# A change to a kernel

A Trainium2 kernel in raw Bass. Each change is traced through the code before it is run; then its result is given, and at the end why.

## The inputs

From the reference program:

~~~python
D_MODEL = 1024
BATCH = 1
SEQ = 1024
DEPTH = 1
DEC_BATCH = 8
DEC_SEQ = 8
PAST_LEN = 8192
PAGE_SIZE = 128
EPS = 1e-6
CONV_W = 4
LRU_WIDTH = D_MODEL
LRU_BLOCKS = 16
LRU_BLOCK = LRU_WIDTH // LRU_BLOCKS
LRU_C = 8.0
GLA_HEADS = 4
GLA_DK = D_MODEL // (2 * GLA_HEADS)
GLA_DV = D_MODEL // GLA_HEADS
GLA_RANK = 16
GLA_TAU = 16.0
GLA_CHUNK = 64
SSD_HEADS = 16
SSD_HEADDIM = D_MODEL // SSD_HEADS
SSD_WIDTH = SSD_HEADS * SSD_HEADDIM
SSD_GROUPS = 2
SSD_STATE = 64
SSD_CHUNK = 64
SSD_CONV_CH = SSD_WIDTH + 2 * SSD_GROUPS * SSD_STATE
MEM_TOKENS = 256
XA_HEADS = 4
XA_HD = D_MODEL // XA_HEADS
D_FF = 256 * (-(-(8 * D_MODEL) // (3 * 256)))
N_BRANCH = 3
IN_SIZES = (LRU_WIDTH, LRU_WIDTH,
            GLA_HEADS * GLA_DK, GLA_HEADS * GLA_DK, GLA_HEADS * GLA_DV, GLA_HEADS * GLA_DV, GLA_RANK,
            SSD_WIDTH, SSD_CONV_CH, SSD_HEADS,
            N_BRANCH * D_MODEL)
N_IN = sum(IN_SIZES)
kernel_name = 'hybrid_lru_gla_ssd_decoder_step'
~~~

The reference program's inputs, by name, type and shape:

~~~text
x_prompt: float32 [1, 1024, 1024]
x_sample: float32 [8, 8, 1024]
mem_prompt: float32 [1, 256, 1024]
state_lru_h: float32 [1, 8, 1024]
state_lru_conv: float32 [1, 8, 3, 1024]
state_gla_S: float32 [1, 8, 4, 128, 256]
state_ssd_h: float32 [1, 8, 16, 64, 64]
state_ssd_conv: float32 [1, 8, 3, 1280]
cache_mem_k: float32 [1, 8, 256, 4, 256]
cache_mem_v: float32 [1, 8, 256, 4, 256]
norm_mix: float32 [1, 1024]
w_in: float32 [1, 1024, 10528]
lru_conv_w: float32 [1, 4, 1024]
lru_conv_b: float32 [1, 1024]
lru_wa: float32 [1, 16, 64, 64]
lru_ba: float32 [1, 1024]
lru_wx: float32 [1, 16, 64, 64]
lru_bx: float32 [1, 1024]
lru_lambda: float32 [1, 1024]
w_lru_out: float32 [1, 1024, 1024]
gla_w_alpha: float32 [1, 16, 512]
gla_b_alpha: float32 [1, 512]
gla_norm: float32 [1, 256]
w_gla_out: float32 [1, 1024, 1024]
ssd_conv_w: float32 [1, 4, 1280]
ssd_conv_b: float32 [1, 1280]
ssd_dt_bias: float32 [1, 16]
ssd_a_log: float32 [1, 16]
ssd_d: float32 [1, 16]
ssd_norm: float32 [1, 1024]
w_ssd_out: float32 [1, 1024, 1024]
w_mix_out: float32 [1, 1024, 1024]
norm_xattn: float32 [1, 1024]
norm_mem: float32 [1, 1024]
w_xq: float32 [1, 1024, 1024]
w_xk: float32 [1, 1024, 1024]
w_xv: float32 [1, 1024, 1024]
w_xo: float32 [1, 1024, 1024]
norm_ffn: float32 [1, 1024]
w_ffn_gate: float32 [1, 1024, 2816]
w_ffn_up: float32 [1, 1024, 2816]
w_ffn_down: float32 [1, 2816, 1024]
norm_final: float32 [1024]
~~~

## The kernel

This version passes the check below. Parts that the changes do not touch are left out, as marked.

~~~python
from contextlib import ExitStack
import concourse.bass as bass
from concourse import mybir
F32 = mybir.dt.float32
F32R = mybir.dt.float32r
ALU = mybir.AluOpType
ACT = mybir.ActivationFunctionType
AX_X = mybir.AxisListType.X
P = 128
D = 1024
DT = D // P
LP = 1024
NB = 8
LS = 8
TS = NB * LS
T = LP + TS
TT = LP // P
GROUPS = [(0, 384), (384, 384), (768, 320)]
EPS = 1e-6
CW = 4
HIST = CW - 1
GH, DK, DV, GCH = 4, 128, 256, 64
SH, HD, NS = 16, 64, 64
SCC = D + 4 * NS
# ... lines 25 to 30 stand in the diff
WT = 1152
SLOTS = 3
GELU_C = 0.7978845608028654
C_LX, C_LG, C_Q, C_K, C_V, C_R, C_LOW = 0, 1024, 2048, 2560, 3072, 4096, 5120
C_Z, C_XBC, C_DT, C_GATE = 5136, 6160, 7440, 7456
R_CONV, R_H0, R_CW, R_CB, R_BA, R_BX, R_LAM = 0, 24, 32, 36, 37, 38, 39
R_NMIX, R_NX, R_NFFN, R_NFIN, R_NMEM, R_NSSD, R_GLA, NROW = 40, 41, 42, 43, 44, 45, 46, 47
Q_CONV, Q_CW, Q_CB, QROW = 0, 24, 28, 29
def gap_parts(b, tiles, gaps):
    parts, steps = {}, 3 * DT
    todo = [(t, g) for t in tiles for g in range(len(GROUPS))]
    at = 0
    for gap, n in gaps:
        parts[gap] = []
        while n:
            m = min(n, steps - at)
            parts[gap].append((f"og{b}_{todo[0][0]}", *todo[0], at, at + m))
            at, n = at + m, n - m
            if at == steps:
                at = 0
# ... lines 51 to 65 left out
for _b in range(NB):
# ... lines 67 to 72 left out
def plan():
# ... lines 74 to 80 left out
    def banks(name, n=len(GROUPS)):
        jobs.extend(f"{name}:{g}" for g in range(n))
# ... lines 83 to 170 left out
    for t in range(DT):
        use([("xv", t * P)], f"mv{t}", n=1)
        if t == 1:
            banks("kt1", 2)
        if t == 3:
            banks("vt0", 2)
    banks("vt1", 2)
    for t in range(DT):
        use([("xq", t * P)], f"xq{t}")
# ... lines 180 to 190 stand in the diff
    for c in range(FC + 1):
        for i in range(2 if c < FC else 0):
            use([("fg", (2 * c + i) * P)], f"fg{c}_{i}")
            use([("fu", (2 * c + i) * P)], f"fu{c}_{i}")
        for i in range(2 if c else 0):
            use([("fd", (c - 1, i))], *(f"fd{c - 1}_{t}" for t in range(4 * i, 4 * i + 4)))
    for c in range(TT + 1):
        banks(f"yt{c}", 2)
# ... lines 199 to 213 left out
def build(nc, ins, outs):
    I, O = ins, outs
    ctx = ExitStack()
    with ctx:
        def sb(name, shape, dt=F32):
            return ctx.enter_context(nc.sbuf_tensor(name, shape, dt))
        def sem(name):
            return ctx.enter_context(nc.semaphore(name))
# ... lines 222 to 228 stand in the diff
        Hh = at("Hh", [P, DT, T], F32R, 0)
        Hl = at("Hl", [P, DT, T], F32R, HALF)
        Yh = at("Yh", [P, DT, T], F32R, 2 * HALF)
        Yl = at("Yl", [P, DT, T], F32R, 3 * HALF)
        YA = at("YA", [P, 2 * DT, T], F32, 2 * HALF)
        X = at("X", [P, DT, T], F32, 2 * HALF)
        XT = at("XT", [P, 2, TT + 1, P], F32, 3 * HALF + 24 * D)
        MNh = at("MNh", [P, DT, M], F32R, 3 * HALF)
        MNl = at("MNl", [P, DT, M], F32R, 3 * HALF + 4 * DT * M)
        KM = at("KM", [P, 2, D], F32, 3 * HALF + 8 * DT * M)
# ... lines 239 to 245 stand in the diff
        ident = sb("ident", [P, P])
        ones = sb("ones", [P, P])
        m_le = sb("m_le", [P, P])
        m_gt = sb("m_gt", [P, P])
        m_ch = sb("m_ch", [P, P])
        s_le = sb("s_le", [TS, TS])
        s_gt = sb("s_gt", [TS, TS])
        seqcol = sb("seqcol", [TS, NB])
        seqm = sb("seqm", [P, NB, TS], mybir.dt.bfloat16)
# ... lines 255 to 261 stand in the diff
        CQ = at("CQ", [P, CT, 27], F32, SMALL + 4 * (NPQ + 39 * DT))
        SG = at("SG", [P, 2, GROUPS[0][1]], F32, SMALL)
        NSC = sb("NSC", [P, DT])
        LAM = sb("LAM", [P, 4, DT])
        EPSC = sb("EPSC", [P, 1])
        ST = sb("ST", [P, 48])
        def wk(i, n=WT, off=0):
            return WK[:, i * WT + off:i * WT + off + n]
        PS = ctx.enter_context(nc.psum_tensor("PS", [P, RING, 512], F32))
        PM = ctx.enter_context(nc.psum_tensor("PM", [P, 2, 512], F32))
# ... lines 272 to 301 left out
        def XDT(q):
# ... lines 303 to 305 left out
            if g == 0:
                return Yhf[0:TS, :, LP:T].rearrange("p (k a) d -> p k a d", a=2)
            return pairs(wk(5, 512)) if c < TT else pairs(wk(1, 512)[0:TS])
        def XW(q):
            c, g = divmod(q, 2)
            if g == 0:
                return Yhf[:, 4:8, c * P:(c + 1) * P]
            return wk(5, 512, 512).rearrange("p (k w) -> p k w", k=4)
# ... lines 314 to 327 stand in the diff
            return wk(1)[:, 0:T] if t % 2 == 0 else YA[:, min(t + 2, DT - 1)]
        def GB(t):
            return wk(5)[:, 0:T] if t % 2 == 0 else YA[:, t + 1] if t + 1 < DT else wk(0)[:, 0:T]
        def x_rows(c):
            return I["x_prompt"][0, c * P:(c + 1) * P] if c < TT else I["x_sample"].rearrange("b l f -> (b l) f")
        GAIN = wk(7, D)
        merged = nc.dram_tensor("merged", (3, DT, P, T), F32, kind="Internal").ap()
        gates = nc.dram_tensor("gates", (2, DT, P, T), F32, kind="Internal").ap()
# ... lines 336 to 342 left out
        w_loaded = [sem(f"w_loaded{i}") for i in range(SLOTS)]
# ... lines 344 to 355 left out
        def ready(eng, name):
            i, n = JOB[name]
            eng.wait_ge(ps_ready[i], n + 1)
        def read(eng, name):
            i, n = JOB[name]
            eng.wait_ge(ps_free[i], n + 1)
        def free_bank(eng, name):
            i, n = JOB[name]
            if n:
                eng.wait_ge(ps_free[i], n)
# ... lines 366 to 384 left out
        def bank(name):
            return PS[:, JOB[name][0]]
        def done(ins, name):
            ins.then_inc(ps_ready[JOB[name][0]], 1)
        def freed(ins, name):
            ins.then_inc(ps_free[JOB[name][0]], 1)
        n_stores = [0]
        sems = {}
        def S(name):
            if name not in sems:
                sems[name] = sem(name)
            return sems[name]
        def seqs(ap):
            return ap[:, LP:T].rearrange("p (b l) -> p b l", b=NB)
        def bc(ap, n):
            return ap.unsqueeze(2).broadcast_to([ap.shape[0], ap.shape[1], n])
# ... lines 401 to 404 left out
        def _(sp):
# ... lines 406 to 408 left out
            def first_vectors():
                sp.wait_ge(packs_zero, 2)
                for row, name, n in ((R_CW, "lru_conv_w", CW), (R_CB, "lru_conv_b", 1), (R_BA, "lru_ba", 1),
# ... lines 412 to 415 left out
                    sp.dma_start(wk(0)[row:row + n, 0:D], src).then_inc(packs, 16)
                sp.dma_start(wk(0)[R_NFIN:R_NFIN + 1, 0:D], I["norm_final"].unsqueeze(0)).then_inc(packs, 16)
                sp.dma_start(wk(0)[R_CONV:R_CONV + NB * HIST, 0:D],
                              I["state_lru_conv"][0].rearrange("b k f -> (b k) f")).then_inc(packs, 16)
                sp.dma_start(wk(0)[R_H0:R_H0 + NB, 0:D], I["state_lru_h"][0]).then_inc(packs, 16)
                sp.dma_start(wk(0)[R_GLA:R_GLA + 1, 0:GH * DK], I["gla_b_alpha"]).then_inc(packs, 16)
                sp.dma_start(wk(0)[R_GLA:R_GLA + 1, GH * DK:GH * DK + DV], I["gla_norm"]).then_inc(packs, 16)
                pq = WK[:, WT:WT + SCC]
                sp.dma_start(pq[Q_CONV:Q_CONV + NB * HIST],
                              I["state_ssd_conv"][0].rearrange("b k f -> (b k) f")).then_inc(packs, 16)
                sp.dma_start(pq[Q_CW:Q_CW + CW], I["ssd_conv_w"][0]).then_inc(packs, 16)
                sp.dma_start(pq[Q_CB:Q_CB + 1], I["ssd_conv_b"]).then_inc(packs, 16)
                for i, name in enumerate(("lru_wa", "lru_wx")):
                    blocks = I[name][0].rearrange("(t two) i j -> two i t j", two=2)
                    for h in range(2):
                        sp.dma_start(YA[64 * h:64 * h + 64, DT:2 * DT, i * P + 64 * h:i * P + 64 * h + 64],
                                      blocks[h]).then_inc(S("wax"), 16)
# ... lines 433 to 443 stand in the diff
                    dst = Wr[:, n % SLOTS].rearrange("p (k a) m -> p k (a m)", k=2)
                    sp.dma_start(dst, tile.rearrange("(k p) m -> p k m", p=P)).then_inc(w_loaded[n % SLOTS], 16)
                elif kind == "lowdt":
                    for i, start in enumerate((C_LOW, C_DT)):
                        tile = I["w_in"][0, :, start:start + 64]
                        ins = sp.dma_start(Wr[:, n % SLOTS, :, 64 * i:64 * i + 64], tile.rearrange("(k p) m -> p k m", p=P))
                        ins.then_inc(w_loaded[n % SLOTS] if i else S("dt_in"), 16)
                else:
                    tile = I[src[kind]][0, :, col:col + P]
                    sp.dma_start(Wr[:, n % SLOTS], tile.rearrange("(k p) m -> p k m", p=P)).then_inc(w_loaded[n % SLOTS], 16)
        @block.gpsimd
        def _(pool):
            chain = [0]
            def link(ins):
                chain[0] += 1
                ins.then_inc(masks, 1)
                pool.wait_ge(masks, chain[0])
# ... lines 461 to 488 left out
            def split_to(end):
                for n in range(splits[0], min(end, NW)):
                    pool.wait_ge(w_loaded[n % SLOTS], 16 * (n // SLOTS + 1))
                    if WLIST[n][0] == "lowdt":
                        pool.wait_ge(S("dt_in"), 16)
                    if WLIST[n][0] not in ("xk", "xv"):
                        pool.tensor_copy(Wh[:, n % SLOTS], Wr[:, n % SLOTS]).then_inc(w_hi, 1)
# ... lines 496 to 541 left out
        def _(pe):
            def project_group(name, w, g, Rh, Rl, last=True):
                t0, n = GROUPS[g]
                free_bank(pe, f"{name}:{g}")
                for k in range(DT):
                    for i, (L, R) in enumerate(((Wh, Rh), (Wh, Rl), (Wl, Rh))):
                        mm = pe.matmul(bank(f"{name}:{g}")[:, 0:n], L[:, w % SLOTS, k, :], R[:, k, t0:t0 + n],
                                       start=(k == 0 and i == 0), stop=(last and k == DT - 1 and i == 2),
                                       skip_group_check=not last)
# ... lines 551 to 599 left out
            def turn(out, in_, n):
                return pe.transpose(out, in_, ident[0:n, 0:n])
# ... lines 602 to 677 left out
            for h in range(GH):
# ... lines 679 to 711 left out
                def outer(c):
                    if h or c:
                        pe.wait_ge(S("s_upd"), 16 * h + c)
                    pe.matmul(PM[:, 0, 0:256], KEt[0:64, c, :], V[0:64, c, :], start=True, stop=True).then_inc(S("ds"), 1)
# ... lines 716 to 720 left out
                for c in range(TT):
# ... lines 722 to 733 left out
                    pe.matmul(out[0:64, 0:DV], QT[:, c * P:c * P + 64], St(2 * c), start=False, stop=True,
                              skip_group_check=True).then_inc(S("inter"), 1)
                    pe.wait_ge(S("s_upd"), 16 * h + c + 1)
                    done(pe.matmul(out[64:128, 0:DV], QT[:, c * P + 64:c * P + 128], St(2 * c + 1), start=False, stop=True,
                                   skip_group_check=True), f"{name}:0")
# ... lines 739 to 744 left out
                for p in range(NB // 2):
# ... lines 746 to 756 left out
                    if p == 0:
                        read(pe, f"{name}:1")
                        free_bank(pe, f"{name}:0")
                        pe.matmul(bank(f"{name}:0")[0:n, 0:DV], att(c)[0:n, 0:n], V[0:n, c, :], start=True, stop=False,
                                  skip_group_check=True)
# ... lines 762 to 803 left out
            def sums(c):
# ... lines 805 to 821 left out
                if c < TT:
                    pe.matmul(PM[:, 0, 32:48], ones[:], da, start=True, stop=True).then_inc(S("cb0"), 1)
# ... lines 824 to 828 left out
                c_dot_b(1).then_inc(S("sums"), 1)
# ... lines 830 to 1022 left out
            def turn_probs(c):
                n = P if c < TT else TS
                name = f"xp{c}"
                pe.wait_ge(S("x_p"), c + 1)
                for k in range(DT):
                    if k % 4 == 0:
                        free_bank(pe, f"{name}:{k // 4}")
                    mm = turn(bank(f"{name}:{k // 4}")[:, k % 4 * P:k % 4 * P + n], Pr(c)[0:n, k * P:(k + 1) * P], n)
                    if k % 4 == 3:
                        done(mm, f"{name}:{k // 4}")
            def attend(c):
                name = f"xv{c}"
                for k in range(DT):
                    if k % 4 == 0:
                        read(pe, f"xp{c}:{k // 4}")
                        free_bank(pe, f"{name}:{k // 4}")
                    for m in range(2):
                        mm = pe.matmul(bank(f"{name}:{k // 4}")[:, k % 4 * P:(k % 4 + 1) * P],
                                       MV[:, m, k * P:(k + 1) * P], PrT(c)[:, k // 2 * 2 + m, :],
# ... lines 1042 to 1109 stand in the diff
            for c in range(FC + 1):
                if c < FC:
                    if c == 0:
                        project_by_tile(("fg0_0", "fu0_0"), FIRST_W["fg", 0], ("nrm_lo", DT))
                    for i in range(1 if c == 0 else 0, 2):
                        for kind in ("fg", "fu"):
                            project(f"{kind}{c}_{i}", FIRST_W[kind, (2 * c + i) * P], Hh, Hl)
                if c:
# ... lines 1118 to 1148 left out
        def _(act):
            chain = [0]
            def link(ins):
                chain[0] += 1
                ins.then_inc(act_chain, 1)
                act.wait_ge(act_chain, chain[0])
# ... lines 1155 to 1191 left out
            def out_jobs(b):
# ... lines 1193 to 1200 left out
                if b > 0:
# ... lines 1202 to 1204 left out
                    for t in range(DT):
                        act.wait_ge(S(f"m_get{t % 2}"), 32 * ((b - 1) * DT // 2 + t // 2 + 1))
                        act.activation(wk(t % 2)[:, 0:T], wk(t % 2)[:, 0:T], ACT.Tanh, scale=0.5).then_inc(S("og_th"), 1)
# ... lines 1208 to 1229 left out
                for k in range(DT):
# ... lines 1231 to 1234 left out
                    act.activation(Hh[:, k], MI(k), ACT.Copy).then_inc(S("mi_hi"), 1)
# ... lines 1236 to 1238 left out
            for c in range(3):
                act.dma_start(XS(c), x_rows(c)).then_inc(S(f"x_in{c}"), 16)
                if c == 0:
                    act.dma_start(GAIN, I["norm_mix"].broadcast_to([P, D])).then_inc(S("gain_in"), 16)
# ... lines 1243 to 1249 left out
            def roots_x(c):
# ... lines 1251 to 1255 left out
                act.activation(ST[0:n, c:c + 1], ST[0:n, c:c + 1], ACT.Sqrt, bias=EPSC[0:n],
                               scale=1.0 / D).then_inc(S("x_std"), 1)
# ... lines 1258 to 1266 left out
            act.activation(LAM[:, 0], LAM[:, 0], ACT.Exp, scale=-1.0).then_inc(S("act_step"), 1)
# ... lines 1268 to 1287 left out
            for t in range(DT):
# ... lines 1289 to 1295 left out
                act.activation(wk(2)[:, 0:T], wk(2)[:, 0:T], ACT.Exp, bias=NSC[:, t:t + 1],
                               scale=NSC[:, t:t + 1]).then_inc(S("a"), 1)
                all_groups(f"li{t}", wk(4), ACT.Tanh, bias=SC[:, t, 2:3], scale=0.5)
                act.wait_ge(S("g_inner"), t + 1)
                act.activation(wk(6)[:, 0:T], wk(6)[:, 0:T], ACT.Tanh, scale=GELU_C).then_inc(S("g_tanh"), 1)
                act.wait_ge(S("u_var"), t + 1)
                act.activation(wk(3)[:, 0:T], wk(3)[:, 0:T], ACT.Sqrt, scale=0.25).then_inc(S("u_mult"), 1)
# ... lines 1303 to 1327 left out
            def load_alpha(h):
                if h >= 2:
                    ready(act, f"ga{h - 2}:2")
                act.dma_start(CB[0:16].rearrange("p k c -> p (k c)")[:, h % 2 * P:h % 2 * P + P],
                              I["gla_w_alpha"][0, :, h * P:(h + 1) * P]).then_inc(S(f"wal{h % 2}"), 16)
# ... lines 1333 to 1342 left out
            for h in range(GH):
# ... lines 1344 to 1350 left out
                for g, (t0, n) in enumerate(GROUPS):
                    ready(act, f"{name}:{g}")
                    act.activation(A[0][:, t0:t0 + n], bank(f"{name}:{g}")[:, 0:n], ACT.Abs,
                                   bias=PV[:, h, R_GLA:R_GLA + 1])
                    freed(act.activation(A[1][:, t0:t0 + n], bank(f"{name}:{g}")[:, 0:n], ACT.Relu,
                                         bias=LAM[:, 3, h:h + 1], scale=-1.0), f"{name}:{g}")
# ... lines 1357 to 1359 left out
                act.activation(A[0], A[0], ACT.Ln, bias=1.0).then_inc(S("gl_ln"), 1)
# ... lines 1361 to 1365 left out
                act.activation(A[3], A[1], ACT.Exp, scale=1.0 / 16).then_inc(S("gl_exp"), 1)
                act.wait_ge(S("gl_d"), h + 1)
                act.activation(A[0], A[0], ACT.Exp, scale=-1.0 / 16).then_inc(S("gl_ed"), 1)
# ... lines 1369 to 1376 left out
                for b in range(3):
                    act.dma_start(Sb(b), I["state_gla_S"][0, b, h]).then_inc(S(f"sb_in{b}"), 16)
# ... lines 1379 to 1457 left out
            def put_turned(name, dst, scratch, t, signal):
# ... lines 1459 to 1462 left out
                act.dma_start(scratch[LP:T, t * P:(t + 1) * P], dst[0:TS, 8]).then_inc(S(signal), 16)
# ... lines 1464 to 1472 left out
            for t in range(CT):
# ... lines 1474 to 1487 left out
                act.activation(wk(5)[:, 0:T], wk(4)[:, 0:T], ACT.Tanh, scale=0.5).then_inc(S("s_th"), 1)
# ... lines 1489 to 1545 left out
            def exp_sums(c):
                n = P if c < TT else TS
                m = 16 if c < TT else 128
                act.wait_ge(S("sums"), c + 1)
                act.activation(EC(c)[0:n], PM[0:n, 0, 0:32], ACT.Exp)
                act.activation(EL(c), PM[:, 0, 32:32 + m], ACT.Exp).then_inc(S("sc_exp"), 1)
# ... lines 1552 to 1560 left out
            def roots_y(q):
# ... lines 1562 to 1565 left out
                act.activation(st, st, ACT.Sqrt, bias=EPSC[0:n], scale=1.0 / 512).then_inc(S("y_std"), 1)
            def hi_y(q):
# ... lines 1568 to 1570 left out
                for k in range(4):
                    ins = act.activation(Yh[:, 4 * g + k, c * P:c * P + n], PM[:, 1, k * P:k * P + n], ACT.Copy,
                                         scale=PV[:, 4 * g + k, R_NSSD:R_NSSD + 1])
# ... lines 1574 to 1627 left out
            act.activation(YI[1][0:TS], PM[0:TS, 1, :], ACT.Copy).then_inc(S("act_step"), 1)
# ... lines 1629 to 1650 left out
            act.dma_start(MV, I["mem_prompt"][0].rearrange("(m p) f -> p m f", p=P)).then_inc(S("mem_in"), 16)
# ... lines 1652 to 1659 left out
            def roots(name):
                for g, (t0, n) in enumerate(GROUPS):
                    ready(act, f"{name}:{g}")
                    freed(act.activation(SQ[:, t0:t0 + n], bank(f"{name}:{g}")[:, 0:n], ACT.Sqrt, bias=EPSC[:],
                                         scale=1.0 / D), f"{name}:{g}")
# ... lines 1665 to 1682 left out
            def hi_weights(n):
                act.wait_ge(w_loaded[n % SLOTS], 16 * (n // SLOTS + 1))
                act.wait_ge(w_hi, n)
                act.activation(Wh[:, n % SLOTS], Wr[:, n % SLOTS], ACT.Copy).then_inc(w_hi, 1)
# ... lines 1687 to 1723 left out
            def probs(c):
                n = P if c < TT else TS
                name = f"xs{c}"
                act.wait_ge(S("x_max"), c + 1)
                if 2 <= c < TT:
                    ready(act, f"xp{c - 2}:1")
                for h in range(XH):
                    ins = act.activation(Pr(c)[0:n, h * M:(h + 1) * M],
                                         bank(f"{name}:{h // 2}")[0:n, h % 2 * M:(h % 2 + 1) * M], ACT.Exp, bias=ST[0:n, 32 + 4 * (c % 2) + h:33 + 4 * (c % 2) + h],
                                         scale=XD ** -0.5,
                                         accum_out=ST[0:n, 40 + 4 * (c % 2) + h:41 + 4 * (c % 2) + h])
                    if h % 2:
                        freed(ins, f"{name}:{h // 2}")
            def turned_probs(c):
                n = P if c < TT else TS
                name = f"xp{c}"
                if 2 <= c < TT:
                    ready(act, f"xv{c - 2}:1")
                for a in range(2):
                    ready(act, f"{name}:{a}")
                    freed(act.activation(PrT(c)[:, 4 * a:4 * a + 4, 0:n],
                                         bank(f"{name}:{a}").rearrange("p (k t) -> p k t", k=4)[:, :, 0:n], ACT.Copy),
                          f"{name}:{a}")
            def outputs(c):
                n = P if c < TT else TS
                name = f"xv{c}" if c < TT else "xw"
                for a in range(2):
                    ready(act, f"{name}:{a}")
# ... lines 1752 to 1787 stand in the diff
                square(1, t)
            roots("fn")
            for k in range(DT):
                act.wait_ge(S("nrm_t"), k + 1)
                act.activation(Hh[:, k], wk(4 + k % 2)[:, 0:T], ACT.Copy).then_inc(S("nrm_hi"), 1)
            for c in range(FC):
                for i in range(2):
# ... lines 1795 to 1816 left out
            for c in range(TT + 1):
# ... lines 1818 to 1821 left out
                for a in range(2):
                    ready(act, f"{name}:{a}")
                    freed(act.activation(wk(c % 2)[0:n, 512 * a:512 * a + 512], bank(f"{name}:{a}")[0:n], ACT.Copy,
                                         scale=ST[0:n, c:c + 1]), f"{name}:{a}")
# ... lines 1826 to 1833 left out
        def _(dve):
            chain = [0]
            def link(ins):
                chain[0] += 1
                ins.then_inc(dve_chain, 1)
                dve.wait_ge(dve_chain, chain[0])
            def stt(out, in0, scalar, in1, op0, op1):
                return dve.scalar_tensor_tensor(out=out, in0=in0, scalar=scalar, in1=in1, op0=op0, op1=op1)
            MUL, ADD, SUB = ALU.mult, ALU.add, ALU.subtract
            def lo_sum(k):
                dve.wait_ge(S("mi_hi"), k + 1)
                dve.tensor_tensor(Hl[:, k], MI(k), Hh[:, k].bitcast(F32), SUB).then_inc(S("mi_lo"), 1)
# ... lines 1846 to 1882 left out
            def scale_x(c):
# ... lines 1884 to 1890 left out
                stt(wk(5 + c % 2)[0:n, 0:D], XS(c)[0:n], ST[0:n, c:c + 1], GAIN[0:n], MUL, MUL).then_inc(S("x_scaled"), 1)
            def lo_x(c):
                n = P if c < TT else TS
                for i in range(2):
                    dve.wait_ge(S("h_hi"), 2 * c + i + 1)
                    ins = dve.tensor_tensor(Hl[:, 4 * i:4 * i + 4, c * P:c * P + n],
# ... lines 1897 to 1940 left out
            for t in range(DT):
# ... lines 1942 to 1961 left out
                dve.tensor_copy(CB[:, t, 28:36], seqs(U)[:, :, LS - 1]).then_inc(S("cb"), 1)
# ... lines 1963 to 1967 left out
                ins = dve.tensor_tensor(Yl[:, t], G, Yh[:, t].bitcast(F32), SUB)
# ... lines 1969 to 1978 left out
            for h in range(GH):
# ... lines 1980 to 1991 left out
                for src, dst, size in ((A[1][:, 0:LP], A[0][:, 0:LP], GCH), (A[1][:, LP:T], A[0][:, LP:T], LS)):
                    s3 = chunks(src, size)
                    ins = dve.tensor_tensor(chunks(dst, size), s3[:, :, size - 1:size]
# ... lines 1995 to 2015 left out
                dve.tensor_tensor(QZ, mid(QT[:, LP:T], NB), seqm[:], MUL).then_inc(S("s_zero"), 1)
# ... lines 2017 to 2025 left out
                dve.tensor_tensor(KEm, mid(KEt[0:TS, 8], NB), bc(seqcol[:], DK), MUL).then_inc(S("kem"), 1)
# ... lines 2027 to 2089 left out
                for v in range(2):
                    dve.wait_ge(S("gy_hi"), 2 * h + v + 1)
                    ins = dve.tensor_tensor(Yl[:, 2 * h + v], RS[v], Yh[:, 2 * h + v].bitcast(F32), SUB)
# ... lines 2093 to 2145 left out
            def tile_sums(c):
# ... lines 2147 to 2150 left out
                for g in range(2):
                    ins = dve.tensor_tensor(CBM[0:n, g * P:g * P + n], PM[0:n, 0, 160 + g * P:160 + g * P + n], le[:], MUL)
# ... lines 2153 to 2170 left out
            def outputs(q):
                c, g = divmod(q, 2)
                n = P if c < TT else TS
                hs = slice(8 * g, 8 * g + 8)
                name = f"sy{q}"
                y = YT[0:n, 0:512]
                st = H_ssd[64 * g:64 * g + 64]
                ready(dve, f"{name}:0")
                if c < TT:
                    ready(dve, f"{name}:1")
                    freed(dve.tensor_tensor(heads(y), heads(bank(f"{name}:1")[0:n]), bc(EC(c)[0:n, hs], HD), MUL),
                          f"{name}:1")
                    kept = mark(dve.tensor_tensor(heads(st), heads(st), bc(EL(c)[64 * g:64 * g + 64, hs], HD), MUL))
                    read(dve, f"{name}:1")
                else:
                    y_state = mark(dve.tensor_tensor(heads(y), heads(YI[g][0:n]), bc(EC(c)[0:n, hs], HD), MUL))
                    dve.wait_ge(dve_chain, y_state)
                freed(dve.tensor_tensor(y, y, bank(f"{name}:0")[0:n], ADD), f"{name}:0")
                if c < TT:
                    dve.wait_ge(dve_chain, kept)
                    ready(dve, f"{name}:2")
                    freed(dve.tensor_tensor(st, st, bank(f"{name}:2")[64 * g:64 * g + 64], ADD), f"{name}:2")
                dve.wait_ge(S("xd"), q + 1)
                read(dve, f"{name}:0")
                ins = dve.tensor_tensor(y, y, wk(3)[0:n, g * 512:(g + 1) * 512], ADD)
                ins.then_inc(S("x_used"), 1)
                dve.wait_ge(S("x_used"), q + 1)
                dve.wait_ge(S(f"z_in{q % 2}"), 16 * (q // 2 + 1))
                dve.tensor_tensor(YZ(q), y, YZ(q), MUL).then_inc(S("y_gated"), 1)
# ... lines 2200 to 2238 left out
            dve.tensor_tensor(CZ, mid(wk(1)[:, LP:T], NB), seqm[:], MUL).then_inc(S("dve_step"), 1)
# ... lines 2240 to 2288 left out
            for i in range(2):
                dve.tensor_scalar(MV[:, i], MV[:, i], ST[:, 30 + i:31 + i], None, MUL).then_inc(S("mem_scaled"), 1)
            for k in range(2, 5):
                add_square(0, k)
            for i in range(2):
# ... lines 2294 to 2305 left out
                dve.tensor_tensor(MNl[:, :, i * P:(i + 1) * P], wk(7, D).rearrange("p (k m) -> p k m", k=DT),
                                  MNh[:, :, i * P:(i + 1) * P].bitcast(F32), SUB).then_inc(S("mem_lo"), 1)
# ... lines 2308 to 2310 left out
            for k in range(DT):
# ... lines 2312 to 2316 left out
                dve.tensor_tensor(Hl[:, k], dst, Hh[:, k].bitcast(F32), SUB).then_inc(S("nrm_lo"), 1)
            def maxima(c):
                n = P if c < TT else TS
                name = f"xs{c}"
                if c >= 2:
                    read(dve, f"xs{c - 2}:1")
                mx = ST[0:n, 32 + 4 * (c % 2):36 + 4 * (c % 2)]
                for a in range(2):
                    ready(dve, f"{name}:{a}")
                    link(dve.tensor_reduce(mx[:, 2 * a:2 * a + 2], bank(f"{name}:{a}")[0:n].rearrange("p (h m) -> p h m", h=2),
                                           AX_X, ALU.max))
                dve.tensor_scalar(mx, mx, -(XD ** -0.5), None, MUL).then_inc(S("x_max"), 1)
            def probs(c):
                n = P if c < TT else TS
                read(dve, f"xs{c}:0")
                read(dve, f"xs{c}:1")
                sums = ST[0:n, 40 + 4 * (c % 2):44 + 4 * (c % 2)]
                link(dve.reciprocal(sums, sums))
                p = Pr(c)[0:n].rearrange("p (h m) -> p h m", h=XH)
                dve.tensor_tensor(p, p, bc(sums, M), MUL).then_inc(S("x_p"), 1)
            def outputs(c):
                n = P if c < TT else TS
                name = f"xv{c}" if c < TT else "xw"
                for a in range(2):
                    cols = slice(c * P, c * P + n)
                    dve.wait_ge(S("xo_hi"), 2 * c + a + 1)
# ... lines 2343 to 2371 stand in the diff
                    freed(dve.tensor_tensor(X[:, t, t0:t0 + n], X[:, t, t0:t0 + n], bank(f"{name}:{g}")[:, 0:n], ADD),
                          f"{name}:{g}")
            for t in range(DT):
                add_to_x(f"xo{t}", t)
                if t >= 2:
                    add_square(1, t - 1)
            add_square(1, DT - 1)
# ... lines 2379 to 2392 left out
            for c in range(FC + 1):
                for i in range(2 if c < FC else 0):
# ... lines 2395 to 2408 left out
                    dve.tensor_tensor(Fl[:, c % 2, i], h, Fh[:, c % 2, i].bitcast(F32), SUB).then_inc(S("f_lo"), 1)
# ... lines 2410 to 2420 left out
            dve.reciprocal(ST[0:TS, TT:TT + 1], ST[0:TS, TT:TT + 1]).then_inc(S("nrm_rs"), 1)
# ... lines 2422 to 2432 left out
def kernel(**inputs):
# ... lines 2434 to 2438 left out
    ins = {name: nc.dram_tensor(f"in_{name}", arrays[f"in_{name}"].shape, F32, kind="ExternalInput").ap()
           for name in _INS}
    outs = {name: nc.dram_tensor(f"out_{name}", shape, F32, kind="ExternalOutput").ap() for name, shape in _OUTS}
# ... lines 2442 to 2444 left out
~~~

## The check

Each version is built for the chip and then run in the instruction-level simulator with its race detector on. The run must end, and the outputs must be finite and agree with the reference within bounds. A version can fail by a data race, a semaphore race, a deadlock, NaN or inf, wrong values, a read of memory that it has not written, or a refusal by the build. The simulator fills memory that was never written with NaN and refuses most reads of bytes that still belong to an earlier tile.

## Change 1, to the kernel above

~~~diff
--- before.py
+++ after.py
@@ -25,6 +25,7 @@
 CT = SCC // P
 M = 256
 XH, XD = 4, 256
+PAIRS = NB // 2
 FF = 2816
 FT = FF // P
 FC = FT // 2
@@ -180,11 +181,19 @@
     banks("xs0", 2)
     for c in range(TT):
         banks(f"xp{c}", 2)
+        if c < PAIRS:
+            banks(f"sk{2 * c}", 4)
         if c + 1 < TT:
             banks(f"xs{c + 1}", 2)
+        if 1 <= c <= PAIRS:
+            banks(f"sp{c - 1}", 1)
+        if c < PAIRS:
+            banks(f"sk{2 * c + 1}", 4)
+        if 1 <= c <= PAIRS:
+            banks(f"so{c - 1}", 1)
         banks(f"xv{c}", 2)
-    for name in (f"xs{TT}", f"xp{TT}", f"xv{TT}", "xw"):
-        banks(name, 2)
+        if 1 <= c <= PAIRS:
+            banks(f"sw{c - 1}", 1)
     for t in range(DT):
         use([("xo", t * P)], f"xo{t}")
     banks("fn")
@@ -222,7 +231,7 @@
         base = -(-nc.sbuf_base // 32) * 32
         NPQ = -(-CT * QROW // 8) * 8
         NSMALL = NPQ + 39 * DT + 27 * CT
-        arena = sb("arena", [P, (4 * DT * T) + SLOTS * DT * P + NSMALL + 8])
+        arena = sb("arena", [P, (4 * DT * T) + 2 * SLOTS * DT * P + NSMALL + 8])
         def at(name, shape, dt, offset):
             return nc.alloc_sbuf_tensor_at(name, shape, dt, offset=base + offset)
         HALF = 4 * DT * T
@@ -239,7 +248,7 @@
         Q = at("Q", [P, DT, T], F32, 3 * HALF)
         Fh = at("Fh", [P, 2, 2, T], F32R, 3 * HALF)
         Fl = at("Fl", [P, 2, 2, T], F32R, 3 * HALF + 16 * T)
-        Wh = sb("Wh", [P, SLOTS, DT, P], F32R)
+        Wh = at("Wh", [P, SLOTS, DT, P], F32R, 4 * HALF + 4 * SLOTS * DT * P)
         Wr = at("Wr", [P, SLOTS, DT, P], F32, 4 * HALF)
         Wl = at("Wl", [P, SLOTS, DT, P], F32R, 4 * HALF)
         WK = sb("WK", [P, 8 * WT])
@@ -255,7 +264,7 @@
         YT = sb("YT", [P, T // 2])
         rmask = YT[:].bitcast(mybir.dt.bfloat16)
         PV = sb("PV", [P, DT, NROW])
-        SMALL = 4 * HALF + 4 * SLOTS * DT * P
+        SMALL = 4 * HALF + 8 * SLOTS * DT * P
         PQ = at("PQ", [P, CT, QROW], F32, SMALL)
         SC = at("SC", [P, DT, 3], F32, SMALL + 4 * NPQ)
         CB = at("CB", [P, DT, 36], F32, SMALL + 4 * (NPQ + 3 * DT))
@@ -314,14 +323,32 @@
         VF = wk(7, D).rearrange("p (k m) -> p k m", k=4)
         MV = WK[:, 2 * WT:2 * WT + 2 * D].rearrange("p (m f) -> p m f", m=2)
         KT_m = WK[:, 0:DT * M].rearrange("p (k m) -> p k m", k=DT)
-        KVb = [WK[:, i * 2 * WT:i * 2 * WT + 2 * D].rearrange("p (m f) -> p m f", m=2) for i in range(2)]
-        KTb = WK[:, 4 * WT:4 * WT + DT * M].rearrange("p (k m) -> p k m", k=DT)
-        PZb = WK[:, 4 * WT:4 * WT + 2 * DT * 120].rearrange("p (a k t) -> p a k t", a=2, k=DT)
-        QZb = WK[:, 6 * WT:6 * WT + 2 * DT * 120].rearrange("p (a k t) -> p a k t", a=2, k=DT)
+        KVh = at("KVh", [P, DT, T], F32, 0)
+        KVl = at("KVl", [P, DT, T], F32, HALF)
+        KTs = at("KTs", [P, 2, DT, M], F32, 4 * HALF)
+        Ps = at("Ps", [P, 2 * M], F32, 4 * HALF + 8 * DT * M)
+        PTs = at("PTs", [P, 4, P], F32, 4 * HALF + 8 * DT * M + 8 * M)
+        Os = at("Os", [P, 2 * XD], F32, 4 * HALF + 8 * DT * M + 16 * M)
+        KV_LOADS = [("k", 0, 0, None), ("k", 1, 1, None), ("k", 2, 2, None), ("k", 3, 3, None),
+                    ("v", 0, 4, None), ("v", 1, 5, None),
+                    ("k", 4, 0, "sk0:3"), ("k", 5, 1, "sk1:3"), ("v", 2, 2, "sk2:3"), ("v", 3, 3, "sk3:3"),
+                    ("k", 6, 4, "so0:0"), ("k", 7, 5, "so0:0"), ("v", 4, 2, "so1:0"), ("v", 5, 3, "so1:0"),
+                    ("v", 6, 4, "sk6:3"), ("v", 7, 5, "sk7:3")]
+        KV_AT, _loads = {}, [0] * 6
+        for _which, _b, _i, _ in KV_LOADS:
+            _loads[_i] += 1
+            KV_AT[_which, _b] = (_i, 32 * _loads[_i])
+        def KV(i):
+            col = M * (1 + i // 2)
+            return (KVl if i % 2 else KVh)[:, :, col:col + M]
+        def first_token(b):
+            return LP + LS * min(b, 4)
+        def own(b):
+            return LP + LS * b - first_token(b)
         def Pr(c):
-            return wk(4 + c % 2 if c < TT else 6, D)
+            return wk(4 + c % 2, D)
         def PrT(c):
-            return wk(6 + c % 2 if c < TT else 7, D).rearrange("p (k t) -> p k t", k=DT)
+            return wk(6 + c % 2, D).rearrange("p (k t) -> p k t", k=DT)
         SQ = wk(6)[:, 0:T]
         NSUM, NSQ = DT + 1, DT + 2
         def XC(t):
@@ -433,11 +460,22 @@
                 for c in range(3, TT + 1):
                     sp.wait_ge(S("x_scaled"), c - 2)
                     sp.dma_start(XS(c)[0:P if c < TT else TS], x_rows(c)).then_inc(S(f"x_in{c % 3}"), 16)
+            def load_caches():
+                ready(sp, f"xq{DT - 1}:2")
+                for which, b, i, free in KV_LOADS:
+                    if free:
+                        ready(sp, free)
+                    for m in range(2):
+                        sp.dma_start(KV(i)[:, XH * m:XH * m + XH], I[f"cache_mem_{which}"][0, b, m * P:(m + 1) * P])\
+                            .then_inc(S(f"kv_in{i}"), 16)
             for n, (kind, col, _) in enumerate(WLIST):
                 if n == SLOTS:
                     first_vectors()
                 if n >= SLOTS:
                     ready(sp, WLIST[n - SLOTS][2])
+                if kind == "xo" and col == 0:
+                    load_caches()
+                    ready(sp, f"sw{PAIRS - 1}:0")
                 if kind == "fd":
                     c, half = col
                     tile = I["w_ffn_down"][0, 2 * c * P:(2 * c + 2) * P, half * 512:half * 512 + 512]
@@ -1042,68 +1080,78 @@
                                        start=(m == 0), stop=(m == 1))
                     if k % 4 == 3:
                         done(mm, f"{name}:{k // 4}")
+            def turn_keys(b):
+                i, n = KV_AT["k", b]
+                pe.wait_ge(S(f"kv_in{i}"), n)
+                for h in range(XH):
+                    name = f"sk{b}:{h}"
+                    free_bank(pe, name)
+                    for k in range(2):
+                        for m in range(2):
+                            mm = turn(bank(name)[:, (2 * k + m) * P:(2 * k + m + 1) * P],
+                                      KV(i)[:, XH * m + h, k * P:(k + 1) * P], P)
+                    done(mm, name)
+            def sample_scores(b):
+                t0 = first_token(b)
+                if b >= 4 and b % 2 == 0:
+                    pe.wait_ge(S("sp_e"), b // 2 - 1)
+                for h in range(XH):
+                    read(pe, f"sk{b}:{h}")
+                for k in range(2):
+                    for h in range(XH):
+                        mm = pe.matmul(PM[32 * h:32 * h + 32, b // 2 % 2, b % 2 * M:(b % 2 + 1) * M],
+                                       Q[:, 2 * h + k, t0:t0 + 32], KTs[:, b % 2, 2 * h + k, :],
+                                       start=(k == 0), stop=(k == 1))
+                mm.then_inc(S("kb_s"), 1)
+            def turn_sample_probs(j):
+                name = f"sp{j}:0"
+                pe.wait_ge(S("sp_p"), j + 1)
+                free_bank(pe, name)
+                for i in range(4):
+                    mm = turn(bank(name)[:, i * P:(i + 1) * P], Ps[:, i * P:(i + 1) * P], P)
+                done(mm, name)
+            def sample_attend(j):
+                name = f"so{j}:0"
+                read(pe, f"sp{j}:0")
+                free_bank(pe, name)
+                for i in range(2):
+                    buf, n = KV_AT["v", 2 * j + i]
+                    pe.wait_ge(S(f"kv_in{buf}"), n)
+                    for m in range(2):
+                        for h in range(XH):
+                            mm = pe.matmul(bank(name)[32 * h:32 * h + 32, i * XD:(i + 1) * XD],
+                                           PTs[:, 2 * i + m, 32 * h:32 * h + 32], KV(buf)[:, XH * m + h, :],
+                                           start=(m == 0), stop=(m == 1))
+                done(mm, name)
+            def turn_sample_out(j):
+                name = f"sw{j}:0"
+                read(pe, f"so{j}:0")
+                free_bank(pe, name)
+                for i in range(4):
+                    mm = turn(bank(name)[:, i * P:(i + 1) * P], Os[:, i * P:(i + 1) * P], P)
+                done(mm, name)
             scores(0)
             for c in range(TT):
                 turn_probs(c)
+                if c < PAIRS:
+                    turn_keys(2 * c)
                 if c + 1 < TT:
                     scores(c + 1)
+                if 1 <= c <= PAIRS:
+                    turn_sample_probs(c - 1)
+                if c < PAIRS:
+                    sample_scores(2 * c)
+                    turn_keys(2 * c + 1)
+                if 1 <= c <= PAIRS:
+                    sample_attend(c - 1)
                 attend(c)
-            name = f"xs{TT}"
-            free_bank(pe, f"{name}:0")
-            free_bank(pe, f"{name}:1")
-            for s in range(4 * NB + 2):
-                if s < 4 * NB:
-                    b, h = divmod(s, 4)
-                    if h == 0:
-                        pe.wait_ge(S(f"kv_in{b % 2}"), 16 * (b // 2 + 1))
-                    if s >= 2:
-                        pe.wait_ge(S("kb_e"), s - 1)
-                    for k in range(2):
-                        for m in range(2):
-                            mm = turn(PM[:, s % 2, (2 * k + m) * P:(2 * k + m + 1) * P],
-                                      KVb[b % 2][:, m, (2 * h + k) * P:(2 * h + k + 1) * P], P)
-                    mm.then_inc(S("kb_t"), 1)
-                if s >= 2:
-                    b, h = divmod(s - 2, 4)
-                    pe.wait_ge(S("kb_e"), s - 1)
-                    pe.wait_ge(S("qz"), b + 1)
-                    for k in range(2):
-                        mm = pe.matmul(bank(f"{name}:{h // 2}")[0:TS, h % 2 * M:(h % 2 + 1) * M],
-                                       QZb[:, b % 2, 2 * h + k, 56 - LS * b:120 - LS * b], KTb[:, 2 * h + k, :],
-                                       start=(b == 0 and k == 0 and h % 2 == 0), stop=(b == NB - 1 and k == 1),
-                                       skip_group_check=True)
-                    if b < NB - 1 or h % 2 == 0:
-                        mm.then_inc(S("kb_s"), 1)
-                    else:
-                        done(mm, f"{name}:{h // 2}")
-            turn_probs(TT)
-            name = f"xv{TT}"
-            read(pe, f"xp{TT}:1")
-            free_bank(pe, f"{name}:0")
-            free_bank(pe, f"{name}:1")
-            for b in range(NB):
-                pe.wait_ge(S(f"kv_in{b % 2}"), 16 * (4 + b // 2 + 1))
-                pe.wait_ge(S("pz"), b + 1)
-                for h in range(XH):
-                    for m in range(2):
-                        mm = pe.matmul(bank(f"{name}:{h // 2}")[0:TS, h % 2 * XD:(h % 2 + 1) * XD],
-                                       PZb[:, b % 2, 2 * h + m, 56 - LS * b:120 - LS * b],
-                                       KVb[b % 2][:, m, h * XD:(h + 1) * XD],
-                                       start=(b == 0 and m == 0 and h % 2 == 0), stop=(b == NB - 1 and m == 1),
-                                       skip_group_check=True)
-                    if b == NB - 1 and h % 2:
-                        done(mm, f"{name}:{h // 2}")
-                if b < NB - 1:
-                    mm.then_inc(S("vb"), 1)
-            for k in range(DT):
-                if k % 4 == 0:
-                    read(pe, f"{name}:{k // 4}")
-                    free_bank(pe, f"xw:{k // 4}")
-                mm = turn(bank(f"xw:{k // 4}")[:, k % 4 * P:k % 4 * P + TS], wk(6)[0:TS, k * P:(k + 1) * P], TS)
-                if k % 4 == 3:
-                    done(mm, f"xw:{k // 4}")
-            read(pe, "xw:0")
-            read(pe, "xw:1")
+                if c < PAIRS:
+                    sample_scores(2 * c + 1)
+                if 1 <= c <= PAIRS:
+                    turn_sample_out(c - 1)
+            for a in range(2):
+                read(pe, f"xv{TT - 1}:{a}")
+            read(pe, f"sw{PAIRS - 1}:0")
             for t in range(DT):
                 project(f"xo{t}", FIRST_W["xo", t * P], Hh, Hl)
             sum_up(1, "fn")
@@ -1752,36 +1800,54 @@
                     act.activation(Hh[:, 4 * a:4 * a + 4, c * P:c * P + n],
                                    bank(f"{name}:{a}").rearrange("p (k t) -> p k t", k=4)[:, :, 0:n], ACT.Copy)\
                         .then_inc(S("xo_hi"), 1)
-            def load_kv(b, which):
-                act.dma_start(KVb[b % 2], I[f"cache_mem_{which}"][0, b].rearrange("(m p) h d -> p m (h d)", p=P))\
-                    .then_inc(S(f"kv_in{b % 2}"), 16)
+            def copy_keys(b):
+                for h in range(2):
+                    name = f"sk{b}:{h}"
+                    ready(act, name)
+                    if b >= 2:
+                        act.wait_ge(S("kb_s"), b - 1)
+                    freed(act.activation(KTs[:, b % 2, 2 * h:2 * h + 2].rearrange("p k m -> p (k m)"), bank(name),
+                                         ACT.Copy), name)
+            def sample_probs(j):
+                act.wait_ge(S("sp_max"), j + 1)
+                if j:
+                    ready(act, f"sp{j - 1}:0")
+                for i in range(2):
+                    col = 4 * (j % 2) + i
+                    ins = act.activation(Ps[:, i * M:(i + 1) * M], PM[:, j % 2, i * M:(i + 1) * M], ACT.Exp,
+                                         bias=ST[:, col:col + 1], scale=XD ** -0.5,
+                                         accum_out=ST[:, col + 2:col + 3])
+                ins.then_inc(S("sp_e"), 1)
+            def turned_sample_probs(j):
+                name = f"sp{j}:0"
+                ready(act, name)
+                if j:
+                    ready(act, f"so{j - 1}:0")
+                freed(act.activation(PTs[:].rearrange("p k t -> p (k t)"), bank(name), ACT.Copy), name)
+            def sample_outputs(j):
+                name = f"sw{j}:0"
+                ready(act, name)
+                for i in range(2):
+                    b = 2 * j + i
+                    act.activation(Hh[:, :, LP + LS * b:LP + LS * b + LS].rearrange("p (h k) t -> p h k t", h=XH),
+                                   bank(name)[:, i * XD:(i + 1) * XD].rearrange("p (k h t) -> p h k t", k=2, h=XH)
+                                   [:, :, :, own(b):own(b) + LS], ACT.Copy).then_inc(S("so_hi"), 1)
             probs(0)
             for c in range(TT):
                 turned_probs(c)
+                if c < PAIRS:
+                    copy_keys(2 * c)
                 if c + 1 < TT:
                     probs(c + 1)
+                if 1 <= c <= PAIRS:
+                    turned_sample_probs(c - 1)
+                if c < PAIRS:
+                    copy_keys(2 * c + 1)
                 outputs(c)
-            load_kv(0, "k")
-            load_kv(1, "k")
-            for s in range(4 * NB):
-                act.wait_ge(S("kb_t"), s + 1)
-                if s >= 4:
-                    act.wait_ge(S("kb_s"), s - 3)
-                act.activation(KTb[:, s % 4 * 2:s % 4 * 2 + 2].rearrange("p k m -> p (k m)"), PM[:, s % 2, :], ACT.Copy)\
-                    .then_inc(S("kb_e"), 1)
-                if s % 4 == 3:
-                    b = s // 4
-                    load_kv(b % 2 if b + 2 >= NB else b + 2, "v" if b + 2 >= NB else "k")
-            probs(TT)
-            turned_probs(TT)
-            for b in range(2, NB):
-                act.wait_ge(S("vb"), b - 1)
-                load_kv(b, "v")
-            name = f"xv{TT}"
-            for a in range(2):
-                ready(act, f"{name}:{a}")
-                freed(act.activation(wk(6)[0:TS, 512 * a:512 * a + 512], bank(f"{name}:{a}")[0:TS], ACT.Copy), f"{name}:{a}")
-            outputs(TT)
+                if c < PAIRS:
+                    sample_probs(c)
+                if 1 <= c <= PAIRS:
+                    sample_outputs(c - 1)
             for t in range(DT):
                 for g in range(3):
                     read(act, f"xo{t}:{g}")
@@ -2343,29 +2409,60 @@
                     freed(dve.tensor_tensor(Hl[:, 4 * a:4 * a + 4, cols],
                                             bank(f"{name}:{a}").rearrange("p (k t) -> p k t", k=4)[:, :, 0:n],
                                             Hh[:, 4 * a:4 * a + 4, cols].bitcast(F32), SUB), f"{name}:{a}")
+            def copy_keys(b):
+                for h in range(2, XH):
+                    name = f"sk{b}:{h}"
+                    ready(dve, name)
+                    if b >= 2:
+                        dve.wait_ge(S("kb_s"), b - 1)
+                    freed(dve.tensor_copy(KTs[:, b % 2, 2 * h:2 * h + 2].rearrange("p k m -> p (k m)"), bank(name)), name)
+            def sample_maxima(j):
+                dve.wait_ge(S("kb_s"), 2 * j + 2)
+                mx = ST[:, 4 * (j % 2):4 * (j % 2) + 2]
+                link(dve.tensor_reduce(mx, PM[:, j % 2].rearrange("p (b m) -> p b m", b=2), AX_X, ALU.max))
+                dve.tensor_scalar(mx, mx, -(XD ** -0.5), None, MUL).then_inc(S("sp_max"), 1)
+            def sample_probs(j):
+                dve.wait_ge(S("sp_e"), j + 1)
+                sums = ST[:, 4 * (j % 2) + 2:4 * (j % 2) + 4]
+                link(dve.reciprocal(sums, sums))
+                p = Ps[:].rearrange("p (b m) -> p b m", b=2)
+                dve.tensor_tensor(p, p, bc(sums, M), MUL).then_inc(S("sp_p"), 1)
+            def copy_sample_out(j):
+                name = f"so{j}:0"
+                ready(dve, name)
+                if j:
+                    ready(dve, f"sw{j - 1}:0")
+                freed(dve.tensor_copy(Os[:], bank(name)), name)
+            def sample_outputs(j):
+                name = f"sw{j}:0"
+                for i in range(2):
+                    b = 2 * j + i
+                    dve.wait_ge(S("so_hi"), b + 1)
+                    hi, lo = (A[:, :, LP + LS * b:LP + LS * b + LS].rearrange("p (h k) t -> p h k t", h=XH)
+                              for A in (Hh, Hl))
+                    ins = dve.tensor_tensor(lo, bank(name)[:, i * XD:(i + 1) * XD]
+                                            .rearrange("p (k h t) -> p h k t", k=2, h=XH)[:, :, :, own(b):own(b) + LS],
+                                            hi.bitcast(F32), SUB)
+                freed(ins, name)
             maxima(0)
             probs(0)
             for c in range(TT):
+                if c < PAIRS:
+                    copy_keys(2 * c)
                 if c + 1 < TT:
                     maxima(c + 1)
+                if c < PAIRS:
+                    copy_keys(2 * c + 1)
+                if c + 1 < TT:
                     probs(c + 1)
+                if 1 <= c <= PAIRS:
+                    copy_sample_out(c - 1)
                 outputs(c)
-            link(dve.memset(WK[:, 6 * WT:6 * WT + 2 * DT * 120], 0.0))
-            for b in range(NB):
-                if b >= 2:
-                    dve.wait_ge(S("kb_s"), 4 * (b - 1))
-                dve.tensor_copy(QZb[:, b % 2, :, 56:56 + LS], Q[:, :, LP + LS * b:LP + LS * (b + 1)])\
-                    .then_inc(S("qz"), 1)
-            maxima(TT)
-            probs(TT)
-            link(dve.memset(PZb.rearrange("p a k t -> p (a k t)"), 0.0))
-            read(dve, f"xp{TT}:0")
-            read(dve, f"xp{TT}:1")
-            for b in range(NB):
-                if b >= 2:
-                    dve.wait_ge(S("vb"), b - 1)
-                dve.tensor_copy(PZb[:, b % 2, :, 56:56 + LS], PrT(TT)[:, :, LS * b:LS * (b + 1)]).then_inc(S("pz"), 1)
-            outputs(TT)
+                if c < PAIRS:
+                    sample_maxima(c)
+                    sample_probs(c)
+                if 1 <= c <= PAIRS:
+                    sample_outputs(c - 1)
             def add_to_x(name, t):
                 for g, (t0, n) in enumerate(GROUPS):
                     ready(dve, f"{name}:{g}")
~~~

### Trace

1. Hunks in order.
- `PAIRS = 4`.
- The plan adds `sk{b}` (4 banks each) and `sp/so/sw{j}` (1 each), and drops `xs8/xp8/xv8/xw`.
- The arena doubles its weight area; `Wh` moves into it and `SMALL` shifts.
- New views: `KVh/KVl` over `Hh/Hl`, and `KTs/Ps/PTs/Os` over the weight area. `Pr/PrT` lose their `TT` case.
- SP gains `load_caches` and a wait on `sw3:0` before the xo weights.
- PE, ACT and DVE get the per-pair sample path, with semaphores `kv_in0..5`, `kb_s`, `sp_max`, `sp_e`, `sp_p`, `so_hi`. The old sample block and its `kb_t/kb_e/qz/pz/vb` waits go.

2. Space. `Wr` and `Wh` are 4·3·8·128 = 12288 bytes each, so `SMALL` at 4·HALF+24576 is right. The arena grows by 12288 and the separate `Wh` of 12288 disappears, apart from rounding. `KTs` is 2·8·256·4 = 16384; `Ps` is at +16384, `PTs` at +18432, `Os` at +20480, each 2048. The end, 22528, is below 24576, so nothing reaches `PQ`.

3. Can `KTs` overwrite live weights? The first write follows `ready(act, "sk0:0")`, and PE issues that turn after all xq matmuls. The Trainium skill's TensorE page says matmuls complete in program order, so xq weights are consumed. The next weights enter only after `ready(sp, f"sw{PAIRS - 1}:0")`, by which point PE has finished reading KTs, Ps, PTs and Os. The split of xo weights waits on `w_loaded`. The printed pool copy skips only xk and xv, so `hi_weights` on ACT appears to serve those alone; its calls are left out.

4. `KV(i)` covers columns 256–511, 512–767 or 768–1023 of `Hh` (even i) or `Hl` (odd i). Do `outputs(c)` writes hit live caches?
- Buffers 0,1 belong to tokens of c=2,3. Their last use is turn_keys(4) and (5) at c=2, before `attend(2)`, whose bank `outputs(2)` waits for.
- Buffers 2,3 (c=4,5) are last read by sample_attend(2) at c=3.
- Buffers 4,5 (c=6,7) are last read by sample_attend(3) at c=4.
- The first load waits for `ready(sp, "xq7:2")`, after the projection's reads. Sample results go to columns 1024 and above.

5. `KV_LOADS` reuse. k4 waits sk0:3 and k5 sk1:3; v2 waits sk2:3 and v3 sk3:3; k6,k7 wait so0; v4,v5 wait so1; v6,v7 wait sk6:3, sk7:3. Each reuse follows the last PE read. Two DMAs of 16 make 32, matching `32 * _loads[_i]`, and the next load of a buffer starts only after PE has met the full earlier count. An early increment therefore cannot satisfy a wait.

6. Banks. The plan order xp, sk(2c), xs(c+1), sp, sk(2c+1), so, xv, sw equals PE's order. RING's definition is left out; with two banks for PM and eight in all, six is the natural number. From xs0, indices 0..15 are xs0, xp0, sk0, xs1, sk1, xv0. sk0:2 needs xs0:0 freed by probs(0); xs1 needs xp0 freed; xv0 needs xs1 freed by ACT probs(1), which follows DVE maxima(1). At c=1, sp0 (24) needs sk2:0; sk3 (25–28) needs sk2:1–3 and xs2:0; so0 (29) needs xs2:1; xv1 needs sp0 and sk3:0; sw0 (32) needs sk3:1. At c=2, sk4 needs so0, xv1 and sw0. ACT and DVE reach each release first. At c=4 only sp3, so3, sw3 remain; c=7 has only xp and xv.

7. Cross waits. ACT sample_probs(0) waits `sp_max`, DVE waits `kb_s` 2, and PE gives that after sk1 is copied, which precedes both. `copy_keys(2)` waits `kb_s` ≥ 1. sample_scores(4) waits `sp_e` ≥ 1, so the exp of pair 0 has left PM bank 0. No cycle appears.

8. Does PE read `Q`'s sample columns before they are evacuated? `scores` is left out. However, `read(pe, f"sk{b}:{h}")` covers frees by both ACT (h 0,1) and DVE (h 2,3), each after its own earlier evacuations.

9. Operands. For b=0..7, t0−LP = 0,8,16,24,32,32,32,32, so t0+32 never passes T; own = 0,0,0,0,0,8,16,24. Outputs start at partitions 0/32/64/96, column tiles the Trainium skill's TensorE page lists. A later `start` in the same bank × quadrant clears bits only after the earlier group has ended (k=1 or m=1 is done), so no sum is lost.

10. Layouts. The sk block (2k+m) gives KTs[2h+k, keys]. Ps block 2i+m becomes PTs[2i+m], and `KV(buf)[:, XH*m+h]` has the same keys. Os blocks turn to (k h t) with t=32, and `Hh` is (h k) t. ST columns: maxima 0,1 and sums 2,3, plus 4 for odd pairs, apart from 32–47. `link` separates the DVE pairs.

11. Reuse of the scratch: Ps waits `sp{j-1}`, PTs `so{j-1}`, Os `sw{j-1}`. Each waits for PE's reader.

12. Do ACT and DVE read one sw bank together? ACT increments `so_hi` per b, so DVE may start i=0 while ACT reads i=1 of the same bank. The Trainium skill's PSUM page counts read against read as a collision on the chip, and no wait orders these two. The bytes differ (i·XD) and nothing is written. By its cost rows, ACT's two 64-column reads take about 0.4 µs. At c=1..3 DVE first does a reciprocal and a 512-column multiply (about 0.6 µs for the multiply) after `sp_e`; at c=4 it is in a 512-column PSUM subtract of about 0.66 µs. Overlap is then unlikely, though not excluded.

13. End. PE reads `xv7` and `sw3`; DVE's in-order frees cover earlier columns before xo.

14. Weighing: data flow, counts and bank order close. The riskiest new access is the shared sw bank read. No printed line orders it, but as two reads of disjoint columns, with DVE busy past ACT's reads, it probably draws no report. Cache loads over `Hh/Hl` are closed by `ready(sp, f"xq{DT - 1}:2")`. The forecast is a pass, with a bank conflict as the main rival.

Verdict before the run: it passes the check (chance of passing: 64 in 100).

### Result

The version failed with a data race.

~~~text
PsumBankConflict: PSUM bank conflict (core 0): DVE READ(PS) and the earlier Activation READ(PS) both use PSUM bank 1, partitions 0-31, and nothing orders them: the earlier instruction is Activation instruction #1230 and engine DVE is only synchronized with Activation instructions through #1229.
Prior Instruction I-23248 : ACT Activation out=[dt.float32r@Hh_49_set+1032:[[8704, 128], [1088, 8], [1, 8]]] in=[dt.float32@PS_set+768:[[3072, 128], [32, 4], [128, 2], [1, 8]], 0, 1, 0] func=ActivationFunctionType.Copy  update:S[so_hi]++1
Current Instruction I-26924 : DVE TensorTensor wait:S[so_hi]>=1 out=[dt.float32r@Hl_50_set+1024:[[8704, 128], [1088, 8], [1, 8]]] in=[dt.float32@PS_set+512:[[3072, 128], [32, 4], [128, 2], [1, 8]], dt.float32@Hh_49_set+1024:[[8704, 128], [1088, 8], [1, 8]]] op=AluOpType.subtract 
~~~

## Trying a fix

Step 12 found it: DVE's `wait:S[so_hi]>=1` admits its `PS_set+512` read after Activation #1229, while Activation #1230 still reads `PS_set+768` in the same bank. DVE must wait for both copies of pair j, hence `so_hi` at `2 * j + 2`.

~~~diff
--- before.py
+++ after.py
@@ -2438,5 +2438,5 @@
                 for i in range(2):
                     b = 2 * j + i
-                    dve.wait_ge(S("so_hi"), b + 1)
+                    dve.wait_ge(S("so_hi"), 2 * j + 2)
                     hi, lo = (A[:, :, LP + LS * b:LP + LS * b + LS].rearrange("p (h k) t -> p h k t", h=XH)
                               for A in (Hh, Hl))
~~~

ACT increments `so_hi` twice per pair, without waiting for DVE between its copies, so `2 * j + 2` is reached, at most 8, and closes no cycle. Both DVE reads then follow both ACT reads, and the free follows them. The `xv` copies already wait per bank. The remaining risk is a later fault in pairs 1 to 3, cache reuse or the left-out lines that the first report hid; the traced waits and counts make a pass likely. Chance of passing: 84 in 100.

The patched version passed the check.

The pass confirms that waiting for both of ACT's copies of a pair removes the reported conflict, and that pairs 1 to 3, cache reuse and the left-out lines hid no fault that this check finds; the patched version was not run on a chip. It cures the fault. It gives up only the overlap of DVE's first subtract with ACT's second copy, which the shared bank forbids. Signalling once per pair on ACT's side would be the other place to mend.

## Why change 1 failed

The bank × quadrant rule on the PSUM page that step 12 cites decides the case: two engines may not access one bank and quadrant together, reads against reads and disjoint columns included. Before the change each `xo_hi` step covered a whole bank, so the per-piece wait was enough. By that page, a chip on which the reads overlap raises `PSUM_COLLISION` and mostly returns wrong data.

The trace in hindsight. Step 12 had the pair, the rule and the missing order, then closed on timing: "Overlap is then unlikely, though not excluded." Step 14 added that two reads of disjoint columns would probably draw no report. The race detector asks for an order, not an estimate. The PSUM page counts disjoint columns of one bank and quadrant as a collision, and it asks for a semaphore guard by bank and quadrant. By step 14's own ranking, this one unclosed place should have set the forecast.

The neighbouring `outputs(c)` shows the contrast. Its wait is also per piece, but each `a` has its own bank `{name}:{a}`, so ACT's next read is elsewhere.

The durations in step 12 follow the cost rows but order nothing. Step 6's guess of six banks is borne out by the message's partition stride, 3072 = 6 × 512. The patched version leaves the buffer reuse and bank order of steps 5 and 6 as they were, and it passed.

To carry over. When two engines share one PSUM bank and the producer signals per piece, check that every access the other engine makes to that bank and quadrant, reads included, is ordered before or after the consumer's access. A duration estimate does not replace that order.
